# A change to a kernel

A Trainium2 kernel in Tile. Each change is traced through the code before it is run; then its result is given, and at the end why.

## The inputs

From the reference program:

~~~python
D_MODEL = 2048
BATCH = 1
SEQ = 256
DEPTH = 1
EPS = 1e-6
GLA_HEADS = 8
GLA_DV = D_MODEL // 2 // GLA_HEADS
GLA_DK = GLA_DV // 2
GLA_GATE_RANK = 16
GLA_GATE_NORMALIZER = 16.0
GLA_CHUNK = 64
MOBA_HEADS = 8
MOBA_HEAD_DIM = D_MODEL // 2 // MOBA_HEADS
MOBA_BLOCK = 256
MOBA_TOPK = 3
MOBA_QCHUNK = 32
ROPE_THETA = 500000.0
ROPE_DIMS = MOBA_HEAD_DIM // 4
PEER_HEADS = 8
PEER_N_KEYS = 128
PEER_N_EXPERTS = PEER_N_KEYS * PEER_N_KEYS
PEER_QUERY_DIM = 256
PEER_TOPK = 16
PEER_TOKEN_CHUNK = 128
IN_SPLITS = (GLA_HEADS * GLA_DK, GLA_HEADS * GLA_DK, GLA_HEADS * GLA_DV, GLA_HEADS * GLA_DV, GLA_GATE_RANK,
             MOBA_HEADS * MOBA_HEAD_DIM, MOBA_HEADS * MOBA_HEAD_DIM, MOBA_HEADS * MOBA_HEAD_DIM)
IN_WIDTH = sum(IN_SPLITS)
MIX_WIDTH = GLA_HEADS * GLA_DV + MOBA_HEADS * MOBA_HEAD_DIM
kernel_name = "hybrid_gla_moba_peer_adaln"
_drawn_inputs = setup_inputs
def setup_inputs(seed: int = 0) -> dict:
    key = jax.random.key(seed)
    ks = jax.random.split(key, 16)
    D = D_MODEL
    nrm = lambda k, shape, s: jax.random.normal(k, shape, jnp.float32) * s
    return {
        "x": nrm(ks[0], (BATCH, SEQ, D), 1.0),
        "c": nrm(ks[1], (BATCH, D), 1.0),
        "positions": jnp.broadcast_to(jnp.arange(SEQ, dtype=jnp.int32)[None, :], (BATCH, SEQ)),
        "w_ada": nrm(ks[2], (D, 6 * D), 0.5 * D ** -0.5),
        "b_ada": nrm(ks[3], (6 * D,), 0.01),
        "norm1_g": 1.0 + nrm(ks[4], (D,), 0.02),
        "w_in": nrm(ks[5], (D, IN_WIDTH), D ** -0.5),
        "gla_w_a2": nrm(ks[6], (GLA_GATE_RANK, GLA_HEADS * GLA_DK), GLA_GATE_RANK ** -0.5),
        "gla_b_a": nrm(ks[7], (GLA_HEADS * GLA_DK,), 0.1),
        "gla_norm_g": 1.0 + nrm(ks[8], (GLA_DV,), 0.02),
        "moba_q_norm_g": 1.0 + nrm(ks[9], (MOBA_HEAD_DIM,), 0.02),
        "moba_k_norm_g": 1.0 + nrm(ks[10], (MOBA_HEAD_DIM,), 0.02),
        "w_out": nrm(ks[11], (MIX_WIDTH, D), MIX_WIDTH ** -0.5),
        "norm2_g": 1.0 + nrm(ks[12], (D,), 0.02),
        "peer_w_q": nrm(ks[13], (D, PEER_HEADS * PEER_QUERY_DIM), D ** -0.5),
        "peer_sub_keys": nrm(ks[14], (PEER_HEADS, 2, PEER_N_KEYS, PEER_QUERY_DIM // 2), (PEER_QUERY_DIM // 2) ** -0.5),
        "peer_u": nrm(jax.random.fold_in(ks[15], 0), (PEER_N_EXPERTS, D), D ** -0.5),
        "peer_v": nrm(jax.random.fold_in(ks[15], 1), (PEER_N_EXPERTS, D), 1.0),
    }
def setup_inputs(seed=0):
    import zlib
    import numpy as np
    out = dict(_drawn_inputs(seed))
    spreads = {}
    factors = {'norm1_g': 3.979,
     'gla_b_a': 3.576,
     'gla_norm_g': 16.518,
     'moba_q_norm_g': 23.573,
     'moba_k_norm_g': 8.0,
     'norm2_g': 8.0}
    for name, (base, spread) in spreads.items():
        noise = np.random.default_rng([zlib.crc32(name.encode()), seed]).standard_normal(out[name].shape)
        drawn = base * np.exp(spread * noise) if base else spread * noise
        out[name] = __import__('jax').numpy.asarray(drawn.astype(out[name].dtype))
    for name, factor in factors.items():
        out[name] = (out[name] * factor).astype(out[name].dtype)
    return out
~~~

## The kernel

This version passes the check below. Parts that the changes do not touch are left out, as marked.

~~~python
import math
from contextlib import ExitStack
import numpy as np
import concourse.bass as bass
import concourse.tile as tile
from concourse import mybir
from concourse._compat import with_exitstack
F32 = mybir.dt.float32
F32R = mybir.dt.float32r
F16 = mybir.dt.float16
I32 = mybir.dt.int32
U32 = mybir.dt.uint32
AF = mybir.ActivationFunctionType
OP = mybir.AluOpType
# ... lines 15 to 17 left out
T = 256
KB = D // 128
EPS = 1e-6
NJ = 128
GROUPS = ((0, 16), (16, 24), (40, 24))
DENSE = 64
HEAD = 4
AHEAD = 22
EARLY = 8
ATLAST = 3
ROOM = 8
IDLE = 1
START = 2
SPLITS = 3
LOADS = 7
EARLYX = 4
WFIRST = 5
WMORE = 2
ON_V = (121,)
ANGLES = 12
SMALL = 2
FIRST_COLS = ((0, 2), (16, 2), (2, 2), (18, 2))
# ... lines 40 to 46 stand in the diff
LAG = 2
SLOPE = 20
MORE = 42
GATE_SCALE = 4096.0
NEG = -3.0e38
MASKED = -1.0e30
def _pieces(value, bits, n):
    out, rest = [], value
    for _ in range(n - 1):
        e = math.floor(math.log2(abs(rest)))
        step = 2.0 ** (e - bits + 1)
        p = math.trunc(rest / step) * step
        out.append(p)
        rest -= p
    out.append(float(np.float32(rest)))
    return out
@with_exitstack
def hybrid_layer(ctx, tc, x, xt, c, pos, w_ada0, w_ada, w_gate, b_cols, n1g, w_in, w_ga, wa2, ba, gla_g, q_g, k_g,
                 w_out, n2g, w_q, keys, u, v, out, dbg=None):
    nc = tc.nc
    V, S, G, P = nc.vector, nc.scalar, nc.gpsimd, nc.tensor
# ... lines 68 to 74 left out
    def const(shape, dtype, name):
        return consts.tile(shape, dtype, name=name)
    ccol = const([128, KB], F32, "ccol")
    jp = const([128, 128], F32, "jp")
    G.iota(jp, pattern=[[1, 128]], base=0, channel_multiplier=-1, allow_small_or_imprecise_dtypes=True)
    ident = const([128, 128], F32, "ident")
    V.tensor_scalar(ident, jp, 0.0, None, op0=OP.is_equal)
# ... lines 82 to 84 left out
    G.iota(io2, pattern=[[1, 128], [0, 2]], base=0, channel_multiplier=0, allow_small_or_imprecise_dtypes=True)
    io16 = const([128, 16], F32, "io16")
    G.iota(io16, pattern=[[1, 16]], base=0, channel_multiplier=0, allow_small_or_imprecise_dtypes=True)
# ... lines 88 to 93 left out
    posi = const([128, 2], I32, "posi")
# ... lines 95 to 98 left out
        raw = pool.tile([128, width], F32, name="raw")
# ... lines 100 to 104 left out
    def rstd_of(pool, ss, n, width, tag):
        r = pool.tile([128, n], F32, name=tag, tag=tag)
        G.tensor_scalar(r, ss, 1.0 / width, EPS, op0=OP.mult, op1=OP.add)
        G.tensor_tensor(r, r, nhalf[:, :n], op=OP.pow)
        return r
    clock = {"PE": 0.0}
    def pe(out, lhs, rhs, **kw):
        clock["PE"] += rhs.free_size() / 1000 * (0.422 if rhs.dtype == F32R else 0.836)
        P.matmul(out, lhs, rhs, **kw)
    def mm3(ps, lh, ll, rh, rl, start, stop):
        pe(ps, lh, rh, start=start, stop=False)
        pe(ps, lh, rl, start=False, stop=False)
        pe(ps, ll, rh, start=False, stop=stop)
    sc = const([128, KB], F32, "sc")
    def ada_step(ch, b, acc, raw):
        for k in range(2):
# ... lines 121 to 124 left out
            else:
                V.scalar_tensor_tensor(acc, w, sc[:, kb:kb + 1], acc, op0=OP.mult, op1=OP.add)
# ... lines 127 to 129 left out
    def mod_of(m, n, acc, ps):
        for k in range(n):
            pe(ps[:, k:k + 1], acc[:, 128 * k:128 * (k + 1)], ones[:, 0:1], start=True, stop=True)
        V.tensor_tensor(mod[:, m:m + n], ps[:, 0:n], bcol[:, m:m + n], op=OP.add)
    def split_hi(r, pool=None, tag="hl"):
        t = (pool or hlp).tile([128, 2, 1024], F32R, name="hl", tag=tag)
        S.activation(t[:, 0], r, AF.Copy)
        return t
    def split_lo(r, t, eng):
        eng.tensor_tensor(t[:, 1], r, t[:, 0].bitcast(F32), op=OP.subtract)
# ... lines 140 to 142 left out
    def shifted(k0, n, zT, which):
        full = w4([128, n, T], "full")
        for k in range(n):
            V.tensor_scalar(full[:, k], zT[:, k], acol[:, which, k0 + k:k0 + k + 1],
                            mod[:, 48 * which + k0 + k:48 * which + k0 + k + 1], op0=OP.mult, op1=OP.add)
        return full
    def hi_of(full, t=None, k0=0, n=4):
        if t is None:
            t = hTp.tile([128, 2, 4, T], F32R, name="hT")
        S.activation(t[:, 0, k0:k0 + n], full, AF.Copy)
        return t
    def lo_of(full, t, k0=0, n=4):
        V.tensor_tensor(t[:, 1, k0:k0 + n], full, t[:, 0, k0:k0 + n].bitcast(F32), op=OP.subtract)
        return t
    def a_cols(which, k0, n=4):
        V.scalar_tensor_tensor(acol[:, which, k0:k0 + n], mod[:, 48 * which + 16 + k0:48 * which + 16 + k0 + n],
                               1.0, ncol[:, which, k0:k0 + n], op0=OP.add, op1=OP.mult)
# ... lines 160 to 163 left out
    adap = front.enter_context(tc.tile_pool(name="adap", bufs=3))
    c1 = front.enter_context(tc.tile_pool(name="c1", bufs=1))
    wk = front.enter_context(tc.tile_pool(name="wk", bufs=2))
    psA = front.enter_context(tc.tile_pool(name="psA", bufs=2, space=PSUM))
    def w4(shape, name, dtype=F32):
        return wk.tile(shape, dtype, name=name, tag="w4", bufs=3)
    def w2(shape, name, dtype=F32):
        return wk.tile(shape, dtype, name=name, tag="w2", bufs=3)
    def mm_ps(name="mm"):
        return psA.tile([128, 512], F32, name=name, tag="mm", bufs=3)
    def tp_ps(name="tp"):
        return psA.tile([128, 512], F32, name=name, tag="tp", bufs=2)
    def at_ps(name="at"):
        return psA.tile([128, 512], F32, name=name, tag="at", bufs=2)
    def big(name, slot):
        return pj.tile([128, 2048], F32, name=name, tag=f"pj{slot}")
    EN = mybir.EngineType
    ordered = ExitStack()
    ordered.enter_context(tc.manual_schedule(engines={EN.PE, EN.DVE, EN.Activation, EN.Pool}))
    def pair_of(name):
# ... lines 184 to 189 stand in the diff
    coming, due, ada = [], [], {"loaded": 0, "done": 0, "step": 0}
    def ada_load():
        if ada["loaded"] < len(columns):
            g, b = columns[ada["loaded"]]
            m, n = groups[g]
            coming.append((load((w_ada0[g, b] if n == 2 else w_ada[m // 4, b]), adap, 1024), m, n, b))
            ada["loaded"] += 1
    def ada_op():
        if not coming:
            return
        raw, m, n, b = coming.pop(0)
        w, nk = 128 * n, 8 // n
        if b == 0:
            ada["acc"] = psA.tile([128, 512], F32, name="acc", tag="acc", bufs=1)
        acc = ada["acc"][:, 0:w]
        for k in range(nk):
            kb = nk * b + k
# ... lines 207 to 209 left out
            elif kb < KB - 1:
                V.scalar_tensor_tensor(acc, part, sc[:, kb:kb + 1], acc, op0=OP.mult, op1=OP.add)
            else:
                total = adap.tile([128, 512], F32, name="total", bufs=2)
                V.scalar_tensor_tensor(total[:, 0:w], part, sc[:, kb:kb + 1], acc, op0=OP.mult, op1=OP.add)
                due.append((m, n, total, ada["done"], ada["step"]))
        ada["done"] += 1
        ada_load()
    def ada_ends(when=lambda done, step: True):
        while due and when(*due[0][3:]):
            m, n, total = due.pop(0)[:3]
            mod_of(m, n, total, tp_ps("ada_ps"))
    def ada_until(n):
        while ada["done"] < n:
# ... lines 224 to 226 left out
        ada_ends(lambda done, step: done < n)
# ... lines 228 to 234 left out
    raws, parts = [], []
    def w_load():
        if len(raws) < len(weights_in):
            kind, *at_ = weights_in[len(raws)][:4]
            raws.append(load(w_in[at_[1], at_[0], at_[2]] if kind == "in" else w_out[at_[0], at_[1]], rawp, 1024))
    def w_split(eng=G):
        if len(parts) < len(weights_in):
            parts.append(split(raws[len(parts)], eng))
# ... lines 243 to 251 left out
    cmask = c1.tile([128, 128], F32, name="cmask")
    V.tensor_scalar(cmask, jp, 0.0, MASKED, op0=OP.is_gt, op1=OP.mult)
    low = c1.tile([128, 128], F32, name="low")
    V.tensor_scalar(low, jp, 0.0, 0.0625, op0=OP.is_ge, op1=OP.mult)
    V.memset(low[0:64, 64:128], 0.0)
    upp = c1.tile([128, 128], F32, name="upp")
    V.tensor_scalar(upp, jp, 0.0, 0.0625, op0=OP.is_lt, op1=OP.mult)
    V.memset(upp[64:128, 0:64], 0.0)
    allow = c1.tile([128, 128], U32, name="allow")
    V.tensor_scalar(allow, low, 0.0, None, op0=OP.is_gt)
    zeros = c1.tile([128, 128], F32, name="zeros")
    V.memset(zeros, 0.0)
    chunk_of = c1.tile([128, 2], F32, name="chunk_of")
# ... lines 265 to 270 stand in the diff
    for tt in range(2):
        for hf in range(2):
            S.activation(w4([128, 1024], "sq"), xs[tt][:, 1024 * hf:1024 * (hf + 1)], AF.Square, accum_out=ss[tt][:, hf:hf + 1])
    rs = []
    for tt in range(2):
        V.tensor_tensor(ss[tt][:, 0:1], ss[tt][:, 0:1], ss[tt][:, 1:2], op=OP.add)
        for _ in range(2 - 2 * tt):
            ada_op()
        rs.append(rstd_of(wk, ss[tt][:, 0:1], 1, D, "rs"))
    for tt in range(2):
        S.activation(xs[tt], xs[tt], AF.Copy, scale=rs[tt])
    zTt = [hTp.tile([128, 2048], F32, name=name, tag="hT") for name in ("zTa", "zTb")]
    def turn_x(p2s):
        for p2 in p2s:
            ps = tp_ps()
            for k in range(2):
                for tt in range(2):
                    kb = 2 * p2 + k
                    P.transpose(ps[:, 256 * k + 128 * tt:256 * k + 128 * (tt + 1)], xs[tt][:, 128 * kb:128 * (kb + 1)], ident)
            S.activation(zTt[p2 // 4][:, 512 * (p2 % 4):512 * (p2 % 4 + 1)], ps, AF.Copy)
            yield
    for _ in turn_x(range(EARLYX)):
        pass
    while ada["done"] < 8:
        ada_op()
        if ada["done"] in (WFIRST, WFIRST + 1):
            w_load()
    h1 = [None] * 4
    def first_h(q, k0=0, n=4):
# ... lines 300 to 305 left out
        h1[q] = hi_of(full, h1[q], k0, n)
        yield
        lo_of(full, h1[q], k0, n)
# ... lines 309 to 312 left out
        w_load()
    run(first_h(0, 0, 2))
    parts.append(split(raws[0], V))
    w_split()
    wa2t = c1.tile([32, 512], F32, name="wa2t")
    glag = c1.tile([128, 128], F32, name="glag")
    qkg = c1.tile([128, 2, 32], F32, name="qkg")
    qkcol = c1.tile([128, 2], F32, name="qkcol")
    wga = w2([128, KB * 16], "wga")
    while ada["done"] < 10:
        ada_op()
# ... lines 324 to 341 stand in the diff
            D_.dma_start(out=qkg[:, i], in_=bass.AP(tensor=g.tensor, offset=g.offset, ap=[[0, 128], [1, 32]]))
# ... lines 343 to 388 stand in the diff
            for k in ks:
                ts, cs_ = slice(128 * tt, 128 * (tt + 1)), slice(512 * (k % 2), 512 * (k % 2 + 1))
                mm3(pss[tt], h1[q][:, 0, k, ts], h1[q][:, 1, k, ts], part[:, 0, cs_], part[:, 1, cs_],
                    first and k == ks[0], last and k == ks[1])
        if not last:
# ... lines 394 to 406 stand in the diff
                S.activation(o, pss[tt], AF.Copy)
# ... lines 408 to 418 stand in the diff
    scale = 128.0 ** -0.5
    def rope(tt, i):
        src, dst = ((mq, qT), (mk, kT))[i]
        s3 = src[:, 1024 * tt:1024 * (tt + 1)].rearrange("p (h d) -> p h d", h=8)
        sq = w4([128, 8, 128], "sq")
        S.activation(sq, s3, AF.Square)
        yield
        ss8 = wk.tile([128, 8], F32, name="ss8")
        V.tensor_reduce(ss8, sq, AX.X, OP.add)
        yield
        r = rstd_of(wk, ss8, 8, 128, "rs8")
        yield
        qn = w4([128, 8, 128], "qn")
        for h in range(8):
            S.activation(qn[:, h], s3[:, h], AF.Copy, scale=r[:, h:h + 1])
        yield
        rt = w2([128, 4, 8, 16], "rt")
        for j, half in enumerate((0, 1, 1, 0)):
            V.tensor_tensor(rt[:, j], qn[:, :, 16 * half:16 * (half + 1)],
                            tabs[:, i, tt, j:j + 1].to_broadcast([128, 8, 16]), op=OP.mult)
        V.tensor_tensor(qn[:, :, 0:16], rt[:, 0], rt[:, 1], op=OP.subtract)
        V.tensor_tensor(qn[:, :, 16:32], rt[:, 2], rt[:, 3], op=OP.add)
        yield
        yield
        d3 = dst.rearrange("p (h t) -> p h t", h=8)
        for h4 in range(2):
            ps = tp_ps()
            for h in range(4):
                P.transpose(ps[:, 128 * h:128 * (h + 1)], qn[:, 4 * h4 + h], ident)
            S.activation(d3[:, 4 * h4:4 * h4 + 4, 128 * tt:128 * (tt + 1)],
                         ps.rearrange("p (h t) -> p h t", h=4), AF.Copy, scale=qkcol[:, i:i + 1])
    def attend(tt, h0):
        nk, nh = tt + 1, 4 // (tt + 1)
        ps = at_ps()
        for h in range(nh):
            pe(ps[:, 128 * nk * h:128 * nk * (h + 1)], qT[:, 256 * (h0 + h) + 128 * tt:256 * (h0 + h) + 128 * (tt + 1)],
                     kT[:, 256 * (h0 + h):256 * (h0 + h) + 128 * nk], start=True, stop=True)
        yield
        sm = w2([128, nh, 128 * nk], "sm")
        ps3 = ps.rearrange("p (h k) -> p h k", h=nh)
        if nk == 2:
            V.tensor_scalar(sm[:, :, 0:128], ps3[:, :, 0:128], scale, None, op0=OP.mult)
        V.scalar_tensor_tensor(sm[:, :, 128 * tt:], ps3[:, :, 128 * tt:], scale,
                               cmask[:, None, :].to_broadcast([128, nh, 128]), op0=OP.mult, op1=OP.add)
        mx = wk.tile([128, nh], F32, name="mx")
        V.tensor_reduce(mx, sm, AX.X, OP.max, negate=True)
        yield
        den = wk.tile([128, nh], F32, name="den")
        for h in range(nh):
# ... lines 468 to 474 stand in the diff
            for kt in range(nk):
                P.transpose(pt[:, 128 * (nk * h + kt):128 * (nk * h + kt + 1)], sm[:, h, 128 * kt:128 * (kt + 1)], ident)
        pT = w2([128, 512], "pT")
        S.activation(pT, pt, AF.Copy)
        yield
        po = at_ps()
        for h in range(nh):
            for kt in range(nk):
                pe(po[:, 128 * h:128 * (h + 1)], mv[:, 1024 * kt + 128 * (h0 + h):1024 * kt + 128 * (h0 + h + 1)],
                         pT[:, 128 * (nk * h + kt):128 * (nk * h + kt + 1)], start=kt == 0, stop=kt == nk - 1)
        yield
        mt = mixm[h0 // 4]
        po3 = po[:, 0:128 * nh].rearrange("p (h t) -> p h t", h=nh)
        hs, ts = slice(h0 % 4, h0 % 4 + nh), slice(128 * tt, 128 * (tt + 1))
        S.activation(mt[:, 0, hs, ts], po3, AF.Copy)
        V.tensor_tensor(mt[:, 1, hs, ts], po3, mt[:, 0, hs, ts].bitcast(F32), op=OP.subtract)
    gaT = c1.tile([32, T], F32, name="gaT")
    V.memset(gaT, 1.0)
    mixg = []
    def gate_silu():
        for tt in range(2):
            g2 = gg[:, 1024 * tt:1024 * (tt + 1)]
            S.activation(g2, g2, AF.Silu)
        yield
        for tt in range(2):
            g3 = gg[:, 1024 * tt:1024 * (tt + 1)].rearrange("p (h d) -> p h d", h=8)
# ... lines 501 to 512 stand in the diff
        pz = [at_ps("pz"), at_ps("pz")]
        for tt in range(2):
            pe(pz[tt], gaT[0:17, 128 * tt:128 * (tt + 1)], wa2t[0:17], start=True, stop=True)
        yield
        for tt in range(2):
            ku = quarter(tt, 3)
            S.activation(ku, pz[tt], AF.Abs)
            S.activation(ku, ku, AF.Exp, scale=-1.0)
        for tt in range(2):
            ku = quarter(tt, 3)
            S.activation(ku, ku, AF.Ln, bias=1.0)
        yield
        for tt in range(2):
            V.scalar_tensor_tensor(quarter(tt, 0), pz[tt], 0.0, quarter(tt, 3), op0=OP.min, op1=OP.subtract)
        yield
        pb = [at_ps("pb"), at_ps("pb")]
        for tt in range(2):
            pe(pb[tt], low, quarter(tt, 0), start=True, stop=True)
        yield
        for tt in range(2):
            S.activation(quarter(tt, 1), pb[tt], AF.Exp)
            S.activation(quarter(tt, 2), pb[tt], AF.Exp, scale=-1.0)
        yield
        pu = [at_ps("pu"), at_ps("pu")]
        for tt in range(2):
# ... lines 538 to 540 left out
        for tt in range(2):
# ... lines 542 to 544 left out
        for tt in range(2):
            S.activation(quarter(tt, 3), pu[tt], AF.Exp)
        for tt in range(2):
            pss = []
            for i in range(2):
                pss.append(tp_ps())
                for hp in range(4):
                    P.transpose(pss[i][:, 128 * hp:128 * (hp + 1)], quarter(tt, 1 + i)[:, 128 * hp:128 * (hp + 1)], ident)
# ... lines 553 to 556 left out
            for i in range(2):
                S.activation(gTT[:, 1024 * tt + 512 * i:1024 * tt + 512 * (i + 1)], pss[i], AF.Copy)
        pd = at_ps("pd")
        decs = wk.tile([128, 2, 8], F32, name="dec")
        for tt in range(2):
# ... lines 562 to 567 left out
        before = [states[0][:, 0], states[0][:, 1], states[1][:, 0], states[1][:, 1]]
        V.memset(before[0], 0.0)
        pas = []
        def scores(tt, par):
            pa = at_ps("pa")
            qdT, kdT = gTT[:, 1024 * tt:1024 * tt + 512], gTT[:, 1024 * tt + 512:1024 * (tt + 1)]
            rows = slice(64 * par, 64 * par + 64)
            for h in range(4):
                cols = slice(128 * h, 128 * (h + 1))
                pe(pa[:, cols], kdT[rows, cols], qdT[rows, cols], start=True, stop=True)
            return pa
        def masked(tt, par, pa):
            am = quarter(tt, par)
            V.memset(am, 0.0)
            V.copy_predicated(am.rearrange("p (h l) -> p h l", h=4), allow[:, None, :].to_broadcast([128, 4, 128]),
                              pa.rearrange("p (h l) -> p h l", h=4))
        def update(cc):
            tt, trow = cc // 2, slice(64 * (cc % 2), 64 * (cc % 2 + 1))
            pup = tp_ps("pup")
            for hh in range(8):
                rows = slice(64 * (hh % 2), 64 * (hh % 2) + 64)
                pe(pup[rows, 128 * (hh // 2):128 * (hh // 2 + 1)], quarter(tt, 3)[trow, 64 * hh:64 * (hh + 1)],
                         gv[trow, 1024 * tt + 128 * hh:1024 * tt + 128 * (hh + 1)], start=True, stop=True)
            return pup
        def updated(cc, pup):
            for hp in range(4):
                hs, dc = slice(128 * hp, 128 * (hp + 1)), 2 * hp + cc % 2
                V.scalar_tensor_tensor(before[cc + 1][:, hs], before[cc][:, hs], decs[:, cc // 2, dc:dc + 1], pup[:, hs],
                                       op0=OP.mult, op1=OP.add)
        def read(tt):
            qdT = gTT[:, 1024 * tt:1024 * tt + 512]
            po_ = [at_ps("po0"), at_ps("po1")]
            for hh in range(8):
                par, slot = hh % 2, hh // 2
                rows, ocol = slice(64 * par, 64 * par + 64), slice(128 * slot, 128 * (slot + 1))
                for cc in range(2):
                    pe(po_[par][64 * cc:64 * (cc + 1), ocol], qdT[rows, 128 * slot + 64 * cc:128 * slot + 64 * (cc + 1)],
                             before[2 * tt + cc][rows, ocol], start=True, stop=False)
# ... lines 606 to 608 left out
        def taken(tt, po_):
            oo = w4([128, 8, 128], "oo")
            sq = ges[tt][:, 0:1024].rearrange("p (h d) -> p h d", h=8)
            for par in range(2):
                o3 = po_[par].rearrange("p (h d) -> p h d", h=4)
                S.activation(oo.rearrange("p (h b) d -> p b h d", b=2)[:, par], o3, AF.Copy)
                S.activation(sq.rearrange("p (h b) d -> p b h d", b=2)[:, par], o3, AF.Square)
            return oo, sq
        def normed(tt, oo, sq):
            ss8 = wk.tile([128, 8], F32, name="ss8")
            V.tensor_reduce(ss8, sq, AX.X, OP.add)
            yield
# ... lines 621 to 627 stand in the diff
                for h in range(4):
                    P.transpose(ps[:, 128 * h:128 * (h + 1)], oo[:, 4 * h4 + h], ident)
                p3 = ps.rearrange("p (h t) -> p h t", h=4)
                ts = slice(128 * tt, 128 * (tt + 1))
                S.activation(mixg[h4][:, 0, :, ts], p3, AF.Copy)
                V.tensor_tensor(mixg[h4][:, 1, :, ts], p3, mixg[h4][:, 0, :, ts].bitcast(F32), op=OP.subtract)
        pas = [scores(0, 0)]
        pups = update(0)
        yield
        masked(0, 0, pas[0])
        updated(0, pups)
# ... lines 639 to 674 left out
    def residual():
        for n in range(4):
            S.dma_start(out=x2T[:, 4 * n:4 * (n + 1)], in_=xt[n].rearrange("p (k t) -> p k t", k=4))
        yield
    def out_project(half, fb, part):
        mix = (mixm, mixg)[half]
        ps = mm_ps()
        for kb in range(8):
            cs_, m = slice(128 * kb, 128 * (kb + 1)), mix[kb // 4]
            mm3(ps[:, 0:T], part[:, 0, cs_], part[:, 1, cs_], m[:, 0, kb % 4], m[:, 1, kb % 4], kb == 0, kb == 7)
        def after():
            if half == 0:
                ada_until(72 + 8 * (fb // 4))
            V.scalar_tensor_tensor(x2T[:, fb], ps[:, 0:T], mod[:, 32 + fb:33 + fb], x2T[:, fb], op0=OP.mult, op1=OP.add)
            if half == 1:
                active.append(squares(fb))
        return None, after
    def squares(fb):
        if fb % 2 == 0:
            held["sq"] = w2([128, 2, T], "sq2")
        sq = held["sq"][:, fb % 2]
        S.activation(sq, x2T[:, fb], AF.Square)
        yield
        yield
        if fb == 0:
# ... lines 700 to 706 stand in the diff
    active, late, at = [], None, 0
    while len(parts) < SPLITS:
        w_split()
    for step, it in enumerate(items):
        ada["step"] = step
        ada_ends(lambda done, ended: step >= ended + LAG or len(due) > 1)
        if it:
            while len(raws) < min(len(weights_in), at + LOADS):
                w_load()
            w_split(V if step in ON_V else G)
            nxt = (project if it[0] == "in" else out_project)(*it[1:], parts[at])
            at += 1
        else:
# ... lines 720 to 726 stand in the diff
        early, late = nxt or (None, None)
        if early:
            early()
    if late:
        late()
    for g in active:
        run(g)
    if dbg:
        for i, m in enumerate(mixg + mixm):
            dump(f"mix{i}", m.bitcast(F32))
    ktile = big("keys", 4)
    S.dma_start(out=ktile, in_=keys)
    selt = big("sel", 5)
    rs = []
    for tt in range(2):
        r = wk.tile([128, 1], F32, name="rs", tag="rs")
        V.tensor_scalar(r, sums2[tt][:, 0:1], 1.0 / D, EPS, op0=OP.mult, op1=OP.add)
        G.tensor_tensor(r, r, nhalf[:, :1], op=OP.pow)
# ... lines 745 to 748 left out
    for tt in range(2):
        V.tensor_scalar(dg[:, 128 * tt:128 * (tt + 1)], ident, rs[tt], None, op0=OP.mult)
    rows = at_ps("rows")
    pe(rows[:, 0:T], ones, dg, start=True, stop=True)
    h2 = []
    for q in range(4):
# ... lines 755 to 758 left out
        for k in range(4):
            kb = 4 * q + k
            V.scalar_tensor_tensor(full[:, k], x2T[:, kb], acol[:, 1, kb:kb + 1], rows[:, 0:T],
                                   op0=OP.mult, op1=OP.mult)
            S.activation(t[:, 0, k], full[:, k], AF.Identity, bias=mod[:, 48 + kb:49 + kb])
        for k in range(4):
            kb = 4 * q + k
            V.scalar_tensor_tensor(t[:, 1, k], full[:, k], mod[:, 48 + kb:49 + kb], t[:, 0, k].bitcast(F32),
                                   op0=OP.add, op1=OP.subtract)
# ... lines 768 to 771 left out
        for tt in range(2):
# ... lines 773 to 776 left out
    for tt in range(2):
        flat = spread[tt].rearrange("j i t -> (j i t)").rearrange("(p r n) -> p r n", p=128, n=640)
        blank += [(flat[:, r].rearrange("p (a b) -> p a b", a=5), zeros[:, None, :].to_broadcast([128, 5, 128])) for r in range(13)]
# ... lines 780 to 787 left out
    def q_head(h, mid=None):
# ... lines 789 to 791 left out
        for cc, hf in order:
            if h == 0 or hf == 0:
                for f in ((hf,) if h == 0 else range(2)):
                    if h > 0:
                        blank_out()
                    parts[cc, f] = split(load(w_q[2 * h + cc, f], rawp, 1024), (G, V)[cc * f])
            if hf == 0:
                pq[cc] = mm_ps("pq")
        runs = [(cc, 4 * i) for i in range(4) for cc in range(2)] if h == 0 else [(cc, 4 * i) for cc in range(2) for i in range(4)]
        for cc, k0 in runs:
            for kb in range(k0, k0 + 4):
                pt_ = parts[cc, kb // 8]
                cs_ = slice(128 * (kb % 8), 128 * (kb % 8 + 1))
                hq = h2[kb // 4]
                mm3(pq[cc][:, 0:T], pt_[:, 0, cs_], pt_[:, 1, cs_], hq[:, 0, kb % 4], hq[:, 1, kb % 4], kb == 0, kb == KB - 1)
            if mid and (cc, k0) == (0, 4):
                mid()
            if k0 == 12:
                S.activation(qt[:, cc], pq[cc][:, 0:T], AF.Copy)
# ... lines 811 to 813 left out
    def halves(h, qt, pair):
        indf = pair[1]
        val = wk.tile([128, 2, 2, 16], F32, name="val")
        for tt in range(2):
            ps = at_ps("sps")
            for cc in range(2):
                P.matmul(ps[:, 128 * cc:128 * (cc + 1)], qt[:, cc, 128 * tt:128 * (tt + 1)],
# ... lines 821 to 824 left out
            S.activation(sv, ps[:, 0:256].rearrange("p (c k) -> p c k", c=2), AF.Copy)
# ... lines 826 to 837 left out
        G.tensor_tensor(cf[:, :, 0:16], val[:, :, 1], val[:, :, 0, 0:1].to_broadcast([128, 2, 16]), op=OP.add)
        for tt in range(2):
            G.tensor_tensor(cf[:, tt, 16:72].rearrange("p (a b) -> p a b", a=7), val[:, tt, 0, 1:8, None].to_broadcast([128, 7, 8]),
                            val[:, tt, 1:2, 0:8].to_broadcast([128, 7, 8]), op=OP.add)
        G.tensor_tensor(cf[:, :, 72:80], val[:, :, 0, 8:16], val[:, :, 1, 0:1].to_broadcast([128, 2, 8]), op=OP.add)
# ... lines 843 to 845 left out
        for tt in range(2):
# ... lines 847 to 852 left out
    def pick(h, pair):
# ... lines 854 to 861 left out
        G.tensor_scalar(t0, row, 9.0, None, op0=OP.is_ge)
        G.tensor_tensor(t0, t0, col, op=OP.mult)
        G.tensor_scalar(t1, row, 1.0, 8.0, op0=OP.is_equal, op1=OP.mult)
        G.tensor_tensor(row, row, t0, op=OP.add)
        G.tensor_tensor(col, col, t0, op=OP.subtract)
        G.tensor_scalar(row, row, 1.0, 0.0, op0=OP.subtract, op1=OP.max)
        G.tensor_tensor(col, col, t1, op=OP.add)
        eqs = []
        for tt in range(2):
            for cc in range(2):
                eq = w2([128, 2, 16, 16], "eq")
                V.tensor_tensor(eq, ab[:, cc, 32 * tt:32 * (tt + 1)].rearrange("p (h k) -> p h k", h=2)[:, :, :, None].to_broadcast([128, 2, 16, 16]),
                                sixteen[:, None, None, :].to_broadcast([128, 2, 16, 16]), op=OP.is_equal)
                G.tensor_tensor(eq, eq, indf[:, tt, cc, :, None, :].to_broadcast([128, 2, 16, 16]), op=OP.mult)
                eqs.append((eq, sel[:, tt, cc, 16 * h:16 * (h + 2)].rearrange("p (h k) -> p h k", h=2)))
        return eqs
    def picked(eqs):
        for eq, o in eqs:
            V.tensor_reduce(o, eq, AX.X, OP.add)
# ... lines 881 to 883 left out
    def u_half(j, hf):
        return split(load(u[j, :, 1024 * hf:1024 * (hf + 1)], rawp, 1024), G if j < EARLY else V)
    def u_steps(j, place, parts=None):
        pa = place("pa")
        for kb in range(KB):
            if kb % 8 == 0:
                part = parts[kb // 8] if parts else u_half(j, kb // 8)
            cs_ = slice(128 * (kb % 8), 128 * (kb % 8 + 1))
            hq = h2[kb // 4]
            mm3(pa[:, 0:T], part[:, 0, cs_], part[:, 1, cs_], hq[:, 0, kb % 4], hq[:, 1, kb % 4], kb == 0, kb == KB - 1)
# ... lines 894 to 900 left out
    def u_wide(j, pa, parts):
        for kb in range(KB):
            part, cs_ = parts[kb // 8], slice(128 * (kb % 8), 128 * (kb % 8 + 1))
            hq = h2[kb // 4]
            if kb == KB - 1:
                pe(pa[:, 0:T], part[:, 1, cs_], hq[:, 0, kb % 4], start=False, stop=False)
            pe(pa.rearrange("p (s t) -> p s t", s=2), part[:, 0, cs_], hq[:, :, kb % 4], start=kb == 0, stop=kb == KB - 1)
            if kb < KB - 1:
                pe(pa[:, 0:T], part[:, 1, cs_], hq[:, 0, kb % 4], start=False, stop=False)
        def add():
            both = dk.tile([128, T], F32, name="both", tag="wf")
            V.tensor_copy(both, pa[:, 0:T])
            V.tensor_tensor(both, both, pa[:, T:2 * T], op=OP.add)
            S.activation(gel_of(j), both, AF.Gelu)
        return add
    kept = dram.tile([2, 128, 2048], F32, name="kept")
    ctx.enter_context(tc.manual_schedule(engines={mybir.EngineType.PE}))
# ... lines 918 to 932 left out
    for h in range(8):
# ... lines 934 to 936 left out
        else:
            for j in range(ATLAST):
                u_block(j, mm_ps)
        if h in (1, 2):
            tt = h - 1
            for n in range(4):
                ps = tp_ps("back")
                for k in range(4):
                    P.transpose(ps[:, 128 * k:128 * (k + 1)], x2T[:, 4 * n + k, 128 * tt:128 * (tt + 1)], ident)
                if n % 2 == 0:
                    back = w4([128, 1024], "back")
                S.activation(back[:, 512 * (n % 2):512 * (n % 2 + 1)], ps, AF.Copy)
# ... lines 949 to 952 left out
    for j in range(ATLAST, EARLY):
        u_block(j, mm_ps)
    rank(8)
    picked(eqs)
    for tt in range(2):
        ex = wk.tile([128, 8, 16], F32, name="ex")
        V.tensor_tensor(ex, tv[tt], tv[tt][:, :, 0:1].to_broadcast([128, 8, 16]), op=OP.subtract)
        S.activation(ex, ex, AF.Exp)
        den = wk.tile([128, 8], F32, name="ss8")
        V.tensor_reduce(den, ex, AX.X, OP.add)
        V.reciprocal(den, den)
        V.tensor_tensor(sel[:, tt, 2].rearrange("p (h k) -> p h k", h=8), ex,
                        den[:, :, None].to_broadcast([128, 8, 16]), op=OP.mult)
        jm = wk.tile([128, 128], F32, name="jm")
        G.tensor_scalar(jm, sel[:, tt, 1], float(DENSE - 1), 0.0, op0=OP.subtract, op1=OP.max)
        ip = wk.tile([128, 128], F32, name="ip")
        G.tensor_scalar(ip, sel[:, tt, 0], 128.0, jp[:, 0:1], op0=OP.mult, op1=OP.subtract)
        V.scalar_tensor_tensor(place[:, tt], jm, 16384.0, ip, op0=OP.mult, op1=OP.add)
        G.tensor_copy(worth[:, tt], sel[:, tt, 2])
        ps = tp_ps("selT")
        for i in range(3):
            P.transpose(ps[:, 128 * i:128 * (i + 1)], sel[:, tt, i], ident)
        ts = slice(128 * tt, 128 * (tt + 1))
        V.tensor_copy(idx[:, :, ts], ps[:, 0:256].rearrange("p (c t) -> p c t", c=2))
        g_, (hi_, lo_) = ps[:, 256:384].rearrange("p (a b) -> p a b", b=2), (ghl[:, 64 * tt:64 * (tt + 1), i] for i in range(2))
        V.tensor_scalar(hi_, g_, GATE_SCALE, None, op0=OP.mult)
        V.scalar_tensor_tensor(lo_, g_, GATE_SCALE, hi_, op0=OP.mult, op1=OP.subtract)
# ... lines 980 to 983 left out
    dk = ctx.enter_context(tc.tile_pool(name="dk", bufs=2, reuse_waits="tile"))
# ... lines 985 to 992 left out
    def gates_of(n):
        if n not in gates:
            if n % 2:
                gates[n] = [(0, 16, hTp.tile([128, 16, T], F32, name="G", tag="x2", bufs=1)),
                            (16, 8, pj.tile([128, 8, T], F32, name="G", tag="pj5"))]
            else:
                gates[n] = [(0, 24, gp.tile([128, 24, T], F32, name="G", tag="G"))]
        return gates[n]
    def gate_of(j):
        n = group_of[j]
        k = j - GROUPS[n][0]
        return next(t[:, k - k0] for k0, nk, t in gates_of(n) if k0 <= k < k0 + nk)
    def g_hot(n, t0, nt):
# ... lines 1006 to 1009 left out
        V.tensor_tensor(eqj, io2[:, None, j0:j0 + nj].to_broadcast(shape),
                        two(idx[:, 1, t0:t0 + nt])[:, :, None, :].to_broadcast(shape), op=OP.is_equal)
        shape = [128, nt // 2, 2, nj, 2]
        p2 = dk.tile(shape, F16, name="p2")
        V.tensor_tensor(p2, eqj[:, :, None].to_broadcast(shape),
                        ghl[:, t0 // 2:(t0 + nt) // 2, :, None, :].to_broadcast(shape), op=OP.mult)
        p1 = []
        for t8 in range(nt // 8):
            shape = [128, 4, 128, 2]
            p1.append(dk.tile(shape, F16, name="p1"))
            V.tensor_tensor(p1[-1], io2[:, None].to_broadcast(shape),
                            two(idx[:, 0, t0 + 8 * t8:t0 + 8 * (t8 + 1)])[:, :, None, :].to_broadcast(shape), op=OP.is_equal)
        return n, t0, nt, p1, p2
    def g_mm(hot, tag):
        n, t0, nt, p1, p2 = hot
        pg = bank(tag, "pg", (128, nt, 2, GROUPS[n][1]))
        for t in range(nt):
            P.matmul(pg[:, t].rearrange("p s j -> p (s j)"), p1[t // 8][:, t % 8 // 2, :, t % 2],
# ... lines 1028 to 1030 left out
    def g_sum(n, t0, nt, pg):
        for k0, nk, t in gates_of(n):
            nk = min(nk, GROUPS[n][1] - k0)
            if nk > 0:
                V.tensor_reduce(t[:, 0:nk, t0:t0 + nt], pg[:, :, :, k0:k0 + nk].rearrange("p t s j -> p j t s"), AX.X, OP.add)
    for k in range(128):
        for tt in range(2):
            flat = spread[tt].rearrange("j i (t o) -> (j i t) o", o=1)
            G.indirect_dma_start(flat, bass.IndirectOffsetOnAxis(ap=place[:, tt, k:k + 1], axis=0), worth[:, tt, k:k + 1], None,
                                 compute_op=OP.add)
# ... lines 1041 to 1046 left out
    steps, total, done = rest(), 8 * (AHEAD - 1 - EARLY), 0
    for ch in range(16):
        g_sum(*g_mm(g_hot(0, 16 * ch, 16), ("rot", "out31")[ch % 2]))
        while done < total * (ch + 1) // 16:
            next(steps)
            done += 1
# ... lines 1053 to 1060 left out
        raw = load(v[j, :, 1024 * hf:1024 * (hf + 1)], rawp, 1024)
        parts[j, hf] = split_hi(raw, *((pj, f"pj{2 + (2 * j + hf) % 3}") if j < NJ - 1 else ()))
        return raw
    def weights(j, raw):
# ... lines 1065 to 1070 left out
        S.activation(wt[:, 0], wf, AF.Copy)
        split_lo(raw, parts[j, 0], V)
        V.tensor_tensor(wt[:, 1], wf, wt[:, 0].bitcast(F32), op=OP.subtract)
        wts[j] = wt
    calls = {}
    for n in range(1, len(GROUPS)):
# ... lines 1077 to 1081 left out
        for i, step in enumerate(steps):
            calls[step] = todo[len(todo) * i // len(steps):len(todo) * (i + 1) // len(steps)]
            assert len(calls[step]) <= 2
    light = [j for j in range(14, NJ - 20) if len(calls.get(j, ())) < 2]
    ada_at = {light[i * len(light) // 32]: i for i in range(32)}
    def pieces(step):
        c = calls.get(step, [])
# ... lines 1089 to 1108 left out
    for j in range(NJ - 1):
        gate_load(j + 4)
        raws = [v_hi(j, 1)]
        u_prep(j + AHEAD)
        if j + 2 < NJ:
            raws.append(v_hi(j + 1, 0))
# ... lines 1115 to 1123 left out
        if j - 1 in ada_at and ada_at[j - 1] % 8 == 7:
            ada_end(20 + ada_at[j - 1] // 8, ada["acc"], bank("rot", "ada_ps"))
        q = j - (NJ - 14)
        if j == NJ - 16:
            last = gp.tile([128, 3, 2048], F32, name="back", tag="G")
# ... lines 1129 to 1131 left out
        if 0 <= q < 4:
            dg = dk.tile([128, 512], F32, name="ada_acc", bufs=1)
            for k in range(4):
                V.tensor_scalar(dg[:, 128 * k:128 * (k + 1)], ident, mod[:, 80 + 4 * q + k:81 + 4 * q + k], None, op0=OP.mult)
            ps = bank("A", "g2")
            P.matmul(ps, ones, dg, start=True, stop=True)
            S.activation(gate2[:, 512 * q:512 * (q + 1)], ps, AF.Copy)
        split_lo(raws[0], parts[j, 1], V)
# ... lines 1140 to 1143 left out
        for i, (n, tt) in enumerate(order):
# ... lines 1145 to 1149 left out
            rs, ts = slice(512 * (n % 2), 512 * (n % 2 + 1)), slice(128 * tt, 128 * (tt + 1))
            for j_, w_ in js:
                pt_ = parts[j_, n // 2]
                mm3(ps, w_[:, 0, ts], w_[:, 1, ts], pt_[:, 0, rs], pt_[:, 1, rs], st and j_ == j, sp and j_ == js[-1][0])
            if (n, tt) in acc:
                if j == 0:
                    V.tensor_copy(acc[n, tt], ps)
                else:
                    V.tensor_tensor(acc[n, tt], acc[n, tt], ps, op=OP.add)
            if j == NJ - 2:
                ns = slice(512 * n, 512 * (n + 1))
# ... lines 1161 to 1164 left out
                (G, V)[i % 2].tensor_tensor(f, f, back[tt][:, ns], op=OP.add)
# ... lines 1166 to 1168 left out
            if i == 1 and j + 2 < NJ and not later:
                weights(j + 1, raws[1])
            if i == 3 and later:
                g_sum(*later)
                weights(j + 1, raws[1])
# ... lines 1174 to 1177 left out
        if j == NJ - 3:
            raws = [v_hi(NJ - 1, hf) for hf in range(2)]
            weights(NJ - 1, raws[0])
            split_lo(raws[1], parts[NJ - 1, 1], V)
        if j in ada_at:
            n, b = divmod(ada_at[j], 8)
            if b == 0:
                ada["acc"] = dk.tile([128, 512], F32, name="ada_acc", bufs=1)
            ada_step(n, b, ada["acc"], load(w_gate[n, b], rawp, 1024))
def layout(inputs):
    a = {k: np.asarray(v) for k, v in inputs.items()}
    cc = np.ascontiguousarray
    cols = lambda t: cc(t.reshape(-1, 128).T)
    w_in = a["w_in"]
    main = np.concatenate([w_in[:, 3088:6160], w_in[:, 0:3072]], axis=1)
# ... lines 1193 to 1230 left out
~~~

## The check

Each version is built for the chip and then run in the instruction-level simulator with its race detector on. The run must end, and the outputs must be finite and agree with the reference within bounds. A version can fail by a data race, a semaphore race, a deadlock, NaN or inf, wrong values, a read of memory that it has not written, or a refusal by the build. The simulator fills memory that was never written with NaN and refuses most reads of bytes that still belong to an earlier tile. Tile gives a tile its slot at its first write; tiles of one tag take their slots in the order in which the code first writes them, while other ready work may be reordered; a deadlock over slots is found when the kernel is built. The race detector takes semaphore waits and drains, with what follows from them, as order. Queue order serves between TensorE's matmuls and transposes, except in the row-tile case below; on another engine it does not order a compute instruction's write after an earlier compute instruction's read, whatever the distance. It also counts as data races, when nothing orders them, two engines on one PSUM bank and 32-partition quadrant, reads included; two matmuls from different row tiles of one tiling mode into one bank and quadrant; and two Pool instructions in which different Q7 cores both read or both write the same 16 partitions, the cores being counted from each operand's start partition. A wait on an engine's compute instruction covers its earlier compute instructions. Most reads of SBUF or PSUM bytes last written under another tensor's name are refused, padding included.

## Change 1, to the kernel above

~~~diff
--- before.py
+++ after.py
@@ -40,7 +40,7 @@
 FIRSTS = (7, 20, 41, 54)
 ROPES = (65, 66, 69, 73)
 ATTENDS = (76, 79, 79, 83, 85, 86)
-GLA = 90
+GLA = 92
 SILU = 98
 RESID = 88
 LEAD = -30
@@ -184,6 +184,7 @@
         t = hTp.tile([128, 2, 2048], F32, name=name, tag="x2", bufs=1)
         return [t[:, 0], t[:, 1]]
     nc.sync.dma_start(out=ccol, in_=c)
+    nc.sync.dma_start(out=posi, in_=pos)
     chunks = [0, 4, 1, 5, 2, 6, 3, 7, 8, 9, 10, 11, 12, 16, 13, 17, 14, 18, 15, 19]
     groups = list(FIRST_COLS) + [(4 * ch, 4) for ch in chunks[2:]]
     columns = [(g, b) for g, (_, n) in enumerate(groups) for b in range(2 * n)]
@@ -265,6 +266,29 @@
     V.memset(chunk_of, 0.0)
     V.memset(chunk_of[0:64, 0:1], 0.0625)
     V.memset(chunk_of[64:128, 1:2], 0.0625)
+    cs = c1.tile([128, 2, 2, 16], F32, name="cs")
+    tabs = c1.tile([128, 2, 2, 4, 16], F32, name="tabs")
+    freq = c1.tile([128, 16], F32, name="freq")
+    fr = np.power(np.float32(500000.0), -np.arange(16, dtype=np.float32) * np.float32(2.0 / 32))
+    for i in range(16):
+        G.memset(freq[:, i:i + 1], float(fr[i]))
+    posf = c1.tile([128, 2], F32, name="posf")
+    ang = c1.tile([128, 2, 2, 16], F32, name="ang")
+    kk = c1.tile([128, 2, 2, 16], F32, name="kk")
+    magic = 1.5 * 2.0 ** 23
+    def reduce_by(a, k, period, bits, n):
+        V.tensor_scalar(k, a, 1.0 / period, magic, op0=OP.mult, op1=OP.add)
+        V.tensor_scalar(k, k, magic, None, op0=OP.subtract)
+        for p in _pieces(period, bits, n):
+            V.scalar_tensor_tensor(a, k, -p, a, op0=OP.mult, op1=OP.add)
+    V.tensor_copy(posf, posi)
+    for tt in range(2):
+        V.tensor_scalar(ang[:, tt, 1], freq, posf[:, tt:tt + 1], None, op0=OP.mult)
+    reduce_by(ang[:, :, 1], kk[:, :, 1], 2 * math.pi * 4096, 7, 4)
+    reduce_by(ang[:, :, 1], kk[:, :, 1], 2 * math.pi, 10, 3)
+    V.tensor_scalar(ang[:, :, 0], ang[:, :, 1], math.pi / 2, None, op0=OP.add)
+    reduce_by(ang[:, :, 0], kk[:, :, 0], 2 * math.pi, 10, 3)
+    V.tensor_scalar(ang, ang, 3.1415925, -3.1415925, op0=OP.min, op1=OP.max)
     ss = [wk.tile([128, 2], F32, name="ssh") for _ in range(2)]
     for i in range(START):
         ada_op()
@@ -324,18 +348,13 @@
         w_load()
     nc.sync.dma_start(out=wga, in_=w_ga)
     gahl = c1.tile([128, 2, KB * 16], F32R, name="gahl")
-    ga = c1.tile([128, 2, 16], F32, name="ga")
     def small_loads():
         D_ = nc.sync
-        D_.dma_start(out=posi, in_=pos)
         S.activation(gahl[:, 0], wga, AF.Copy)
         yield
-        V.tensor_copy(posf, posi)
         V.tensor_tensor(gahl[:, 1], wga, gahl[:, 0].bitcast(F32), op=OP.subtract)
         D_.dma_start(out=wa2t[0:16], in_=wa2)
         D_.dma_start(out=wa2t[16:17], in_=ba)
-        for tt in range(2):
-            G.tensor_scalar(ang[:, tt, 1], freq, posf[:, tt:tt + 1], None, op0=OP.mult)
         yield
         D_.dma_start(out=glag, in_=bass.AP(tensor=gla_g.tensor, offset=gla_g.offset, ap=[[0, 128], [1, 128]]))
         for i, g in enumerate((q_g, k_g)):
@@ -343,46 +362,23 @@
             D_.dma_start(out=qkcol[:, i:i + 1], in_=bass.AP(tensor=g.tensor, offset=g.offset, ap=[[1, 128], [1, 1]]))
         yield
         D_.dma_start(out=ncol[:, 1], in_=n2g)
-    cs = c1.tile([128, 2, 2, 16], F32, name="cs")
-    tabs = c1.tile([128, 2, 2, 4, 16], F32, name="tabs")
-    freq = c1.tile([128, 16], F32, name="freq")
-    fr = np.power(np.float32(500000.0), -np.arange(16, dtype=np.float32) * np.float32(2.0 / 32))
-    for i in range(16):
-        G.memset(freq[:, i:i + 1], float(fr[i]))
-    posf = c1.tile([128, 2], F32, name="posf")
-    ang = c1.tile([128, 2, 2, 16], F32, name="ang")
-    kk = c1.tile([128, 2, 2, 16], F32, name="kk")
-    magic = 1.5 * 2.0 ** 23
-    def reduce_by(a, k, period, bits, n):
-        V.tensor_scalar(k, a, 1.0 / period, magic, op0=OP.mult, op1=OP.add)
-        V.tensor_scalar(k, k, magic, None, op0=OP.subtract)
-        for p in _pieces(period, bits, n):
-            V.scalar_tensor_tensor(a, k, -p, a, op0=OP.mult, op1=OP.add)
-    def angle_steps():
-        reduce_by(ang[:, :, 1], kk[:, :, 1], 2 * math.pi * 4096, 7, 4)
-        yield
-        reduce_by(ang[:, :, 1], kk[:, :, 1], 2 * math.pi, 10, 3)
-        yield
-        V.tensor_scalar(ang[:, :, 0], ang[:, :, 1], math.pi / 2, None, op0=OP.add)
-        yield
-        reduce_by(ang[:, :, 0], kk[:, :, 0], 2 * math.pi, 10, 3)
-        yield
-        V.tensor_scalar(ang, ang, 3.1415925, -3.1415925, op0=OP.min, op1=OP.max)
-        yield
+    def table_steps():
         S.activation(cs, ang, AF.Sin)
         yield
         V.memset(qkcol[0:32], 1.0)
         for i in range(2):
             for j, (c_, g_) in enumerate(((0, 0), (1, 1), (0, 1), (1, 0))):
-                V.tensor_tensor(tabs[:, i, :, j], cs[:, :, c_], qkg[:, i:i + 1, 16 * g_:16 * (g_ + 1)].to_broadcast([128, 2, 16]), op=OP.mult)
+                G.tensor_tensor(tabs[:, i, :, j], cs[:, :, c_], qkg[:, i:i + 1, 16 * g_:16 * (g_ + 1)].to_broadcast([128, 2, 16]), op=OP.mult)
             yield
-        yield
     mq, mk, mv, gqk, gv, gg = [big(n, i) for i, n in enumerate(("mq", "mk", "mv", "gqk", "gv", "gg"))]
     held = {}
+    def in_ps(name="mm"):
+        held["turn"] = held.get("turn", -1) + 1
+        return (mm_ps if held["turn"] % 5 < 3 or ada["step"] >= ATTENDS[0] - 3 else at_ps)(name)
     def project(q, n, hf, group, part):
         first, last = (q, hf) == group[0], (q, hf) == group[-1]
         if first:
-            held["ps"] = [mm_ps(), mm_ps()]
+            held["ps"] = [in_ps(), in_ps()]
         pss = held["ps"]
         ks = range(2 * hf, 2 * hf + 2)
         for tt in range(2):
@@ -394,13 +390,12 @@
             return None
         pga = None
         if n == 7:
-            pga = mm_ps("pga")
+            pga = in_ps("pga")
             rows = [(q_, k) for q_, hf_ in group for k in range(2 * hf_, 2 * hf_ + 2)]
-            for tt in range(2):
-                for q_, k in rows:
-                    ts, cs_ = slice(128 * tt, 128 * (tt + 1)), slice(16 * (4 * q_ + k), 16 * (4 * q_ + k + 1))
-                    mm3(pga[:, 16 * tt:16 * (tt + 1)], h1[q_][:, 0, k, ts], h1[q_][:, 1, k, ts], gahl[:, 0, cs_], gahl[:, 1, cs_],
-                        (q_, k) == rows[0], (q_, k) == rows[-1])
+            for q_, k in rows:
+                cs_ = slice(16 * (4 * q_ + k), 16 * (4 * q_ + k + 1))
+                mm3(pga[0:16, 0:T], gahl[:, 0, cs_], gahl[:, 1, cs_], h1[q_][:, 0, k], h1[q_][:, 1, k],
+                    (q_, k) == rows[0], (q_, k) == rows[-1])
         def after(tt):
             o = (mq, mk, mv, gqk, gv, gg)[n // 2][:, 1024 * tt + 512 * (n % 2):1024 * tt + 512 * (n % 2 + 1)]
             if q == 0 and hf == 0:
@@ -408,11 +403,10 @@
             else:
                 V.tensor_tensor(o, o, pss[tt], op=OP.add)
             if tt and pga is not None:
-                p3 = pga[:, 0:32].rearrange("p (t r) -> p t r", t=2)
                 if q == 0 and hf == 0:
-                    V.tensor_copy(ga, p3)
+                    V.tensor_copy(gaT[0:16], pga[0:16, 0:T])
                 else:
-                    V.tensor_tensor(ga, ga, p3, op=OP.add)
+                    V.tensor_tensor(gaT[0:16], gaT[0:16], pga[0:16, 0:T], op=OP.add)
         return (lambda: after(0)), (lambda: after(1))
     qT, kT = pair_of("qk")
     mixm = [hTp.tile([128, 2, 4, T], F32R, name="mixm", tag="hT") for _ in range(2)]
@@ -468,7 +462,8 @@
             S.activation(sm[:, h], sm[:, h], AF.Exp, bias=mx[:, h:h + 1], accum_out=den[:, h:h + 1])
         yield
         V.reciprocal(den, den)
-        V.tensor_tensor(sm, sm, den[:, :, None].to_broadcast([128, nh, 128 * nk]), op=OP.mult)
+        for h in range(nh):
+            S.activation(sm[:, h], sm[:, h], AF.Copy, scale=den[:, h:h + 1])
         yield
         pt = tp_ps()
         for h in range(nh):
@@ -501,12 +496,6 @@
             V.tensor_tensor(g3, g3, glag[:, None, :].to_broadcast([128, 8, 128]), op=OP.mult)
             yield
     def gla():
-        pgT = tp_ps("pgT")
-        for tt in range(2):
-            P.transpose(pgT[0:16, 128 * tt:128 * (tt + 1)], ga[:, tt], ident)
-        yield
-        V.tensor_copy(gaT[0:16], pgT[0:16, 0:T])
-        yield
         ges, gTT = [big("ge", 0), None], big("gTT", 1)
         ges[1] = big("ge", 2)
         quarter = lambda tt, i: ges[tt][:, 512 * i:512 * (i + 1)]
@@ -621,7 +610,8 @@
             r = rstd_of(wk, ss8, 8, 128, "rs8")
             V.tensor_tensor(oo, oo, gg[:, 1024 * tt:1024 * (tt + 1)].rearrange("p (h d) -> p h d", h=8), op=OP.mult)
             yield
-            V.tensor_tensor(oo, oo, r[:, :, None].to_broadcast([128, 8, 128]), op=OP.mult)
+            for h in range(8):
+                S.activation(oo[:, h], oo[:, h], AF.Copy, scale=r[:, h:h + 1])
             yield
             for h4 in range(2):
                 ps = tp_ps()
@@ -700,7 +690,7 @@
             sums2.extend(at_ps("ss2") for _ in range(2))
         for tt in range(2):
             pe(sums2[tt][:, 0:1], sq[:, 128 * tt:128 * (tt + 1)], ones[:, 0:1], start=fb == 0, stop=fb == KB - 1)
-    begins = [(SMALL, small_loads()), (ANGLES, angle_steps()), (1, turn_x(range(EARLYX, 8))), (GLA, gla()), (SILU, gate_silu()), (RESID, residual())]
+    begins = [(SMALL, small_loads()), (ANGLES, table_steps()), (1, turn_x(range(EARLYX, 8))), (GLA, gla()), (SILU, gate_silu()), (RESID, residual())]
     begins += zip(FIRSTS, (first_h(0, 2, 2), first_h(1), first_h(2), first_h(3)))
     begins += zip(ROPES, [rope(i % 2, i // 2) for i in range(4)])
     begins += zip(ATTENDS, [attend(*a) for a in ((0, 0), (0, 4), (1, 0), (1, 2), (1, 4), (1, 6))])
@@ -720,7 +710,8 @@
             nxt = None, None
         if late:
             late()
-        while coming and 1.456 * (len(raws) + ada["loaded"]) + LEAD < clock["PE"] + (SLOPE * step + MORE * max(0, step - 58)) / 100:
+        most = ada["done"] + 2
+        while coming and ada["done"] < most and 1.456 * (len(raws) + ada["loaded"]) + LEAD < clock["PE"] + (SLOPE * step + MORE * max(0, step - 58)) / 100:
             ada_op()
         active += [g for at_, g in begins if at_ == step]
         active = [g for g in active if next(g, g) is not g]
~~~

### Trace

1. The hunks, in order.
   - `GLA` goes from 90 to 92.
   - `posi` is loaded right after `ccol`.
   - `cs`, `tabs`, `freq`, `posf`, `ang`, `kk` and the angle reduction move ahead of `ss` and become straight-line code. The `ang` product goes from G to V.
   - `small_loads` loses its position work, and `ga` goes.
   - `angle_steps` becomes `table_steps`, with the `tabs` products on G.
   - `in_ps` spreads projection tiles over tag `mm` (3 banks) and tag `at` (2 banks).
   - `pga` turns into [16, T], with operands swapped, and `after` adds it straight into `gaT[0:16]`.
   - `attend` scales `sm` on S per head.
   - `gla` loses the `pgT` transposes and two yields.
   - `normed` scales `oo` on S per head.
   - `begins` names `table_steps`.
   - The ada loop is capped at two ops per step.

2. Early angles: who writes each operand first? `posi` is a `consts` tile filled by the new DMA, and `V.tensor_copy(posf, posi)` follows in the program. `freq` gets 16 G memsets covering columns 0..15. Then `ang[:, tt, 1]` is written for tt 0 and 1, reduced, and `ang[:, :, 0]` is derived from it and reduced with `kk[:, :, 0]`, whose first access is the write in `reduce_by`. The final clamp reads all of `ang`, and both halves are written by then. `math`, `_pieces` and `c1` already exist at that point. The semaphores are generated from tile accesses, so DMA to V and G to V are ordered. The arithmetic is the same fp32 product; only its engine differs, and the scalar is a [128, 1] fp32 column, legal on VectorE. Closed.

3. Tables: `S.activation(cs, ang, AF.Sin)` starts at step 12 with inputs inside ±3.1415925. `qkg` is loaded by `small_loads`, which starts at step 2 and issues those DMAs at its third turn, step 4. So the G products at steps 13 and 14 read loaded bytes. For i = 0, j = 0..3, each writes `tabs[:, 0, :, j]`, [128, 2, 16], with `cs` [128, 2, 16] and a broadcast `qkg`. All are SBUF operands, which GpSimd may touch. All start at partition 0, so each Q7 core keeps its own 16 partitions, and the Trainium skill's GPSIMD page warns only about a Pool read of partitions another core wrote. `rope` first reads `tabs` some steps after 65. `qkcol[0:32]` is still set to 1 after its load. Closed.

4. `pga`: does the swapped product mean the same thing? A matmul gives `lhsT.T @ rhs`. The stationary operand `gahl[:, 0, cs_]` is [128, 16] and the moving operand `h1[q_][:, 0, k]` is [128, 256], so the output is [16, 256], matching `pga[0:16, 0:T]`. `mm3` forms hi·hi, hi·lo and lo·hi, the same three terms as before. All operands are F32R, and 256 fp32 columns take 1 KiB of one bank.

5. Accumulation flags in `pga`: `start` is set once, at `rows[0]`, and `stop` at `rows[-1]`. Previously two groups shared the bank one after the other; now there is one. Nothing else lives in that tile. V reads only rows 0..15, which the matmuls wrote. Closed.

6. `gaT`: `after` names it before its assignment line, but the closures run only in the step loop, after `gaT = c1.tile([32, T]...)` and `V.memset(gaT, 1.0)`. The group holding (0, 0) copies into rows 0..15 and later groups add. Could an add run before the copy? The old `ga` had the same test on `q == 0 and hf == 0`, and the output `o` obeys it too; the item list itself is left out. Row 16 keeps 1.0, and `gaT[0:17]` meets `wa2t[0:17]`, whose row 16 is `ba`. The transposed form matches what `pgT` used to give: gate rank on partitions, tokens in columns 128·tt onward. No printed line still reads `ga`.

7. Timing of `gla`: formerly the transpose came at 90, the copy at 91, `pz` at 92. Now `pz` is at 92. `pz` reads `gaT`, finished by the last n = 7 `after`. Formerly `ga` had to be complete by 90 in program order, and the printed change leaves the item order alone, so the last add stands before 92. `ges` and `gTT` first writes stay on the same steps as before, so takeover of `pj0`, `pj1` and `pj2` from `mq`, `mk` and `mv` is not moved.

8. `in_ps` slots: turns 0, 1, 2 go to `mm` and 3, 4 to `at`, then repeat. Turn 5 gets the bank of turn 0, turn 8 that of turn 3. A middle case: group A holds turns 5, 6, with `pga` at 7, all `mm`. Group B takes 8, 9, both `at`. Before A's `late()` is issued, at most 3 + 2 = 5 tiles are live, and five banks exist. With A at two tiles and a one-item n = 7 group B at three, the sum is again 5. No wait cycle.

9. The switch at step 73: `ATTENDS[0] - 3` is 73, and from there everything goes to `mm`. Group A opened at step 72 may hold `at` tiles. If it has four items it ends at 75, `early` is issued at the end of 75, and `late` in 76 before `active` is advanced, so `attend` at 76 finds the readers already issued. If a group were longer, would there be a cycle? `attend`'s first turn issues only matmuls, which would wait for V's read of A's tiles. If A's last matmuls stand ahead of `attend`'s, that read needs only earlier matmuls, so it is likely no cycle. The item list is left out, but with four items no loop closes. After 73, three `mm` banks serve as formerly: B's tiles may wait for A's reads on V or S, and those depend only on A's PE work.

10. Do other users of `at` appear before 73? `rope` uses `tp_ps`, the ada ends use `tp_ps`, and `turn_x` uses `tp_ps`. `sums2` comes in the second half of out-projection. PSUM totals mm 3 + tp 2 + at 2 + acc 1 = 8 banks, unchanged. Reuse across tags is by own slot, so no two live tiles share a bank.

11. S scaling in `attend`: `V.reciprocal(den, den)`, a yield, then `S.activation(sm[:, h], sm[:, h], AF.Copy, scale=den[:, h:h+1])` for nh = 4 or 2 heads. Per-partition scale times `sm` equals the old broadcast product. The V-to-S edge on `den` is a tile dependency, and PE transposes follow S. An in-place elementwise ACTIVATE overlaps exactly. In `normed`, `r` is [128, 8] and h runs 0..7, covering all of `oo`. V's multiply by `gg` precedes through the dependency on `oo`. Lifetimes of `r` and `oo` end at the same yields as before.

12. The ada cap: `most = ada["done"] + 2` is computed each step and each op raises `done` by 1, so at most two per step. The columns amount to 16 + 18·8 = 160 ops, of which at least 10 precede the loop. The weight items are 96 in and 32 out, so 128 steps allow 256. A projection item is about 2.6 µs of `clock["PE"]`; with slope, a step needs little over one op. The consumer `ada_until(72 + 8 * (fb // 4))` forces what it needs. Whatever finishes ops 97..160 after the loop is in left-out lines; the cap still lets pacing reach them.

13. Space: `ga`'s 128 bytes leave `c1`, and nothing is added. No sum is needed.

14. Weighing: no step reached a fault. The riskiest new access is the projection's write into an `at` bank near the first `attend`. It closes on `ada["step"] >= ATTENDS[0] - 3` and on the reads in `after` depending only on earlier matmuls. Second is the direct add into `gaT`, closed by the memset standing before the loop. The remaining doubt is the unseen item list and the ada tail. The forecast is a pass.

Verdict before the run: it passes the check (chance of passing: 86 in 100).

### Result

The version passed the check. It also gave the right result on a Trainium2 chip.

## Why change 1 passed

A near version deadlocked:

~~~text
DeadlockException: Deadlock detected!
Tile pz_3132 (needed by I-3134, InstMatmult from kernel.py::113) is waiting for a slot of tag 'at' of pool 'psA' (bufs=2); all of that tag's slots are held by at_3123, pz_3131.
Tile raw_3160 (needed by I-3161, InstDMACopy from kernel.py::103) is waiting for a slot of tag 'raw' (without tag= or offset=, a tile's tag is its name) of pool 'adap' (bufs=3); all of that tag's slots are held by raw_3077, raw_3115, raw_3119.
If the tiles on a line above must be live at the same time, raise bufs= for their tag or give some of them another tag.
  line 1219, in kernel: with tile.TileContext(nc) as tc:
~~~

From that version to this one:

~~~diff
--- before.py
+++ after.py
@@ -40,5 +40,5 @@
 FIRSTS = (7, 20, 41, 54)
 ROPES = (65, 66, 69, 73)
-ATTENDS = (77, 80, 80, 84, 86, 87)
+ATTENDS = (76, 79, 79, 83, 85, 86)
 GLA = 92
 SILU = 98
@@ -435,5 +435,4 @@
         yield
         yield
-        yield
         d3 = dst.rearrange("p (h t) -> p h t", h=8)
         for h4 in range(2):
~~~

The place that decides is the `at` tag, with two banks, where `gla` meets the last `attend`. `GLA = 92` and the removed `pgT` turns put `pz = [at_ps("pz"), at_ps("pz")]` in `gla`'s first turn, at step 92, where it also stood before (90 plus two yields). `attend` takes `po = at_ps()` in its sixth turn and reads it in its seventh.

Here the last start is 86, so `po` is taken at 91 and `S.activation(mt[:, 0, hs, ts], po3, AF.Copy)` and the subtract are issued at 92. That `attend` stands earlier in `active` than `gla`, so the reads precede both `pz` tiles.

The near version starts it at 87: `po` is taken at 92 and read only at 93. One `pz` gets a slot and the second waits. The message fits: pz_3132 waits while at_3123, likely that `po`, and pz_3131 hold the tag. The wait of raw_3160 is likely a consequence. Which later instruction closes the cycle is not named.

The other hunk goes with it. Without the extra yield, the rope started at 73 transposes at 79, in time for `attend(1, 0)` at 79.

The rule comes from the message and code order: in this manual schedule, two slots for three tiles can deadlock when the oldest one's read is issued after the third one's write. The wait alone is not yet a cycle; the queue order of the engines must close it.

The trace in hindsight. The forecast was right, but no step tested the place that decides. Step 7 followed `pz` to step 92 and checked only `gaT` and the `pj` tiles, not the two `at` slots. Steps 9 and 14 put the risk at the first `attend`, step 76; the tight meeting is the last one's `po` at 91, read at 92.

Step 9's argument, "depend only on A's PE work", is not enough alone: the near version's `po` read also needs only earlier matmuls, yet the build found a deadlock.

Step 12, "a step needs little over one op", is false up to step 58 for a plain item: (2.59 + 0.20) / 1.456 - 1 is about 0.92.

Steps 6, 9 and 12 rested on left-out lines. The result settles their doubts about item order, `in_ps` slots and the ada tail.

To carry over. When a staged generator's start or yields move in a hand-ordered schedule, list per step which tiles of each shared PSUM tag are taken and when their reads are issued, including the last user before the next generator starts. Where more tiles than `bufs` are open at a new first write, check that the queue order of the engines does not close a cycle.
